# A change to a kernel

A Trainium2 kernel in raw Bass. Each change is traced through the code before it is run; then its result is given, and at the end why.

## The inputs

From the reference program:

~~~python
D_MODEL = 1024
BATCH = 1
SEQ = 256
DEPTH = 2
HEAD_DIM = 64
RET_HEADS = 4
RET_DK = 64
RET_DV = 128
DIL_HEADS = 4
SB_HEADS = 4
MIX_WIDTH = RET_HEADS * RET_DV + DIL_HEADS * HEAD_DIM + SB_HEADS * HEAD_DIM
IN_SIZES = (RET_HEADS * RET_DK, RET_HEADS * RET_DK, RET_HEADS * RET_DV, RET_HEADS * RET_DV,
            DIL_HEADS * HEAD_DIM, DIL_HEADS * HEAD_DIM, DIL_HEADS * HEAD_DIM,
            SB_HEADS * HEAD_DIM, SB_HEADS * HEAD_DIM, SB_HEADS * HEAD_DIM)
IN_WIDTH = sum(IN_SIZES)
D_FF = 2816
BLOCK = 128
RET_CHUNK = 128
WINDOWS = (128, 512, 2048)
DILATIONS = (1, 4, 16)
ROPE_THETA = 10000.0
ALPHA = (2.0 * DEPTH) ** 0.25
BETA = (8.0 * DEPTH) ** -0.25
LN_EPS = 1e-5
GN_EPS = 1e-6
FFN_RES = 0.5
N_MOD = 9
GRID_W = 64
CTX_LEN = 256
N_Q_HEADS = 8
N_KV_HEADS = 2
ATTN_WIDTH = N_Q_HEADS * HEAD_DIM
KV_WIDTH = N_KV_HEADS * HEAD_DIM
Q_BLOCK = 128
POOL_WINDOWS = (2, 4, 8, 16)
N_POOL_GROUPS = 4
POOL_GROUP_DIM = 128
CONV_WIDTH = D_MODEL
CONV_K = 3
def setup_inputs(seed=0):
    out = dict(first_inputs(seed))
    for name, value in second_inputs(seed + 1).items():
        if name != "x":
            out[name + "_2"] = value
    return out
def setup_inputs(seed=0):
    import zlib
    import numpy as np
    out = dict(_drawn_inputs(seed))
    spreads = {}
    factors = {'b_ada': 5.326,
     'ctx_2': 8.0,
     'c_ctx_2': 5.193,
     'b_mod_2': 8.0,
     'q_norm_g_2': 8.0,
     'k_norm_g_2': 8.0,
     'pool_scale_2': 8.0}
    for name, (base, spread) in spreads.items():
        noise = np.random.default_rng([zlib.crc32(name.encode()), seed]).standard_normal(out[name].shape)
        drawn = base * np.exp(spread * noise) if base else spread * noise
        out[name] = __import__('jax').numpy.asarray(drawn.astype(out[name].dtype))
    for name, factor in factors.items():
        out[name] = (out[name] * factor).astype(out[name].dtype)
    return out
~~~

## The kernel

This version passes the check below. Parts that the changes do not touch are left out, as marked.

~~~python
from contextlib import ExitStack
import numpy as np
import concourse.bass as bass
from concourse import mybir
F32 = mybir.dt.float32
R32 = mybir.dt.float32r
ALU = mybir.AluOpType
ACT = mybir.ActivationFunctionType
AX_X = mybir.AxisListType.X
P = 128
S = 256
TT = S // P
# ... lines 13 to 107 left out
def build(nc, A, out):
    with ExitStack() as ctx:
# ... lines 110 to 169 left out
        psum = ctx.enter_context(nc.psum_tensor("psum", [P, 8, 512], F32))
# ... lines 171 to 290 left out
        m_pe = steps("mixer_pe", "p30 p31 p40 p41 p50 qk2 p51 qk3 p00 qk4 qk5 A0 p01 A1 B0 p10 C0 A2 B1 p11 C1 A3 B2 p20 C2 "
                     "qk0 qk1 B3 A4 C3 A5 C4 C5 p21 out".split())
        m_act = steps("mixer_act", "ev30 ev31 ev40 ev41 ev50 qk2 ev51 ev00 qk4 exp0 ev01 ln1 PT0 ev10 exp2 a1 ev11 PT2 ln3 "
                      "ev20 qk0 a3 gn_sqrt ev21 silu_g".split())
        m_dve = steps("mixer_dve", "rot1 qk3 qk5 max0 p0 na1 rot0 lk1 max2 s1 y0 am1 p2 y1 na3 lk3 y2 qk1 s3 r4 am3 r5 y3 "
                      "gn_var y".split())
# ... lines 297 to 323 left out
        before = {}
# ... lines 325 to 334 left out
        def expert_landed(layer, s, e, first):
            return e * 32 + (slot_landed(f"moe{layer}", s) - (32 if KC - SPARE <= s < KC and not first else 0))
        block = ctx.enter_context(nc.Block())
        @block.sync
        def _(sp):
            def mod_bias_row(job, first=False):
                if not first:
# ... lines 342 to 399 left out
            for l in range(LAYERS):
                ffn_stream(l, 0)
                def mix_chunks(first, end):
                    for n in range(first, end):
# ... lines 404 to 521 left out
        def _(pool):
# ... lines 523 to 553 left out
            def set_cond(job, first=False):
                if not first:
# ... lines 556 to 603 left out
        def _(pe):
            ident = K["ident"]
            def keep_running(bank, n):
                for _ in range(n):
                    pe.matmul(psum[:, bank, 0:256], ident[:, :], K["ones"][:, :].unsqueeze(1).to_broadcast([P, 2, P]),
                              start=True, stop=True, skip_group_check=True)
            def mod_quarter(job, done, c, bank=6, first=None):
                if c == 0:
                    if first is None:
                        pe.wait_ge(mod_taken, job)
                    pe.wait_ge(cond_set, done + 1)
                if first is None:
# ... lines 616 to 618 left out
                w = W_mod[:, c % 2, :] if first is None else first_mod[4 * job + c]
# ... lines 620 to 648 left out
            def turn_tiles(first, waits=None):
                for t in range(TT):
                    if waits:
                        keep_running(0 if t else 7, waits[t])
                    turn_tile(first + t, t)
                if waits:
                    keep_running(0, waits[2])
# ... lines 656 to 716 left out
            def mixer(l):
# ... lines 718 to 731 left out
                def row_sum(n):
                    mod_sum(l * JOBS_LAYER + (FIRST_JOBS + PAIRS + n), MIX_BANK[n], mix_acc[n])
                def heads_turned(g, bank):
                    kind, hb = g // 2, g % 2
                    for n, col in enumerate((QCOL[kind], KCOL[kind])):
                        for t in range(TT):
                            ins = pe.transpose(psum[:, bank, S * n + P * t:S * n + P * t + P],
                                               proj[:, t, col + P * hb:col + P * hb + P], ident[:, :])
                    ins.then_inc(m_pe.sig(f"qk{g}"), 1)
                def scores(b):
                    kind, hb = ATT[b]
                    for hh in range(2):
                        q, k_ = qm[:, NH * kind + 2 * hb + hh, :], kT[:, 2 * kind + hb, :]
                        bk = psum[:, 4 + 2 * (b % 2) + hh, :]
                        if kind == DIL:
                            pe.matmul(bk[:, 0:P], q[:, 0:P], k_[:, 0:P], start=True, stop=True)
                            ins = pe.matmul(bk[:, P:3 * P], q[:, P:S], k_[:, :], start=True, stop=True)
                        else:
                            pe.matmul(bk[:, 0:S], k_[:, 0:P], q[:, :], start=True, stop=True)
                            ins = pe.matmul(bk[:, S:3 * P], k_[:, P:S], q[:, P:S], start=True, stop=True)
                    ins.then_inc(m_pe.sig(f"A{b}"), 1)
                def second(b):
                    kind, hb = ATT[b]
                    bk = psum[:, 4 + 2 * (b % 2):6 + 2 * (b % 2), :]
                    if kind == DIL:
                        pe.wait_ge(m_dve.s, m_dve.at(f"p{b}", l))
                        for hh in range(2):
                            for c in range(3):
                                ins = pe.transpose(bk[:, hh, P * c:P * c + P], att[b % 2][:, hh, P * c:P * c + P], ident[:, :])
                    else:
                        pe.wait_ge(m_dve.s, m_dve.at(f"lk{b}", l))
                        for hh in range(2):
                            lk = stb_z[:, hh, :]
                            pe.matmul(bk[:, hh, 0:3 * P], K["later"][:, :], lk, start=True, stop=False, skip_group_check=True)
                            ins = pe.matmul(bk[:, hh, P:S], K["ones"][:, :], lk[:, S:3 * P], start=False, stop=True,
                                            skip_group_check=True)
                    ins.then_inc(m_pe.sig(f"B{b}"), 1)
                def values(b):
                    kind, hb = ATT[b]
                    if kind == DIL:
                        pe.wait_ge(m_act.s, m_act.at(f"PT{b}", l))
                    elif kind == STB:
                        pe.wait_ge(m_dve.s, m_dve.at(f"am{b}", l))
                    else:
                        pe.wait_ge(m_dve.s, m_dve.at(f"r{b}", l))
                    for hh in range(2):
                        h, w = 2 * hb + hh, VW[kind]
                        pT = dil_pT[:, hh, :] if kind == DIL else att[b % 2][:, hh, :]
                        v = proj[:, :, VCOL[kind] + w * h:VCOL[kind] + w * h + w]
                        if kind == RET:
                            o = [psum[:, t, w * h:w * h + w] for t in range(TT)]
                        else:
                            o = [psum[:, 1 + kind, S * t + w * h:S * t + w * h + w] for t in range(TT)]
                        pe.matmul(o[0], pT[:, 0:P], v[:, 0, :], start=True, stop=True)
                        pe.matmul(o[1], pT[:, P:S], v[:, 0, :], start=True, stop=False)
                        ins = pe.matmul(o[1], pT[:, S:3 * P], v[:, 1, :], start=False, stop=True)
                    ins.then_inc(m_pe.sig(f"C{b}"), 1)
                project(3, 0, 4)
                project(3, 1, 5)
                project(4, 0, 6)
                row_sum(0)
                project(4, 1, 7)
                pe.wait_ge(m_act.s, m_act.at("ev30", l))
                project(5, 0, 4)
                row_sum(1)
                pe.wait_ge(m_act.s, m_act.at("ev40", l))
                pe.wait_ge(m_dve.s, m_dve.at("rot1", l))
                heads_turned(2, 6)
                pe.wait_ge(m_act.s, m_act.at("ev31", l))
                project(5, 1, 5)
                pe.wait_ge(m_act.s, m_act.at("ev41", l))
                heads_turned(3, 7)
                project(0, 0, 0)
                row_sum(2)
                pe.wait_ge(m_act.s, m_act.at("ev51", l))
                heads_turned(4, 6)
                pe.wait_ge(m_dve.s, m_dve.at("qk3", l))
                heads_turned(5, 7)
                scores(0)
                project(0, 1, 1)
# ... lines 812 to 817 stand in the diff
                values(0)
                scores(2)
                second(1)
                pe.wait_ge(m_act.s, m_act.at("ev01", l))
                project(1, 1, 1)
                pe.wait_ge(mod_taken, l * JOBS_LAYER + (FIRST_JOBS + 2 * PAIRS - 2))
                values(1)
                scores(3)
                second(2)
                pe.wait_ge(m_act.s, m_act.at("ev10", l))
                project(2, 0, 0)
                pe.wait_ge(m_dve.s, m_dve.at("y0", l))
                values(2)
                pe.wait_ge(m_dve.s, m_dve.at("rot0", l))
                heads_turned(0, 4)
                heads_turned(1, 5)
                pe.wait_ge(m_act.s, m_act.at("ev11", l))
                row_sum(3)
                second(3)
                pe.wait_ge(m_act.s, m_act.at("qk0", l))
# ... lines 838 to 843 stand in the diff
                pe.wait_ge(mod_taken, l * JOBS_LAYER + (FIRST_JOBS + 2 * PAIRS - 1))
                values(4)
                values(5)
                project(2, 1, 4)
                keep_running(7, 8)
                turn(y_tok, lambda t: (m_dve.s, m_dve.at("y", l)))
                turned(l * 4 + 2)
                times_rows(uT, lambda u: slot(MIX_IN_USES + u), lambda: row_sum(4)).then_inc(m_pe.sig("out"), 1)
            for job in range(FIRST_JOBS):
                for c in range(4):
                    if 4 * job + c == 6:
                        pe.wait_ge(s_const, 16 * (len(CONSTS) - len(MIXER_ONLY)))
                        turn_tiles(1)
                        keep_running(3, 9)
                    if 4 * job + c == 7:
                        keep_running(3, 2)
                    mod_quarter(job, job, c, bank=job, first=job)
            for job in range(FIRST_JOBS):
                pe.wait_ge(mod_taken, job + 1)
                for h in range(2):
                    ins = pe.matmul(psum[:, 2, 8 * job + h:8 * job + 8:2], first_row[job][:, P * h:P * h + P], ident[:, 0:97:32],
                                    start=True, stop=True)
            ins.then_inc(pe_cols, 1)
            keep_running(3, 12)
            for l in range(LAYERS):
                if l:
                    turn_tiles(6 * l + 1, (15, 8, 5))
                turned(l * 4)
                ffn(l, 0)
                turn_tiles(6 * l + 3, (11, 8, 3))
                turned(l * 4 + 1)
                mixer(l)
                turn_tiles(6 * l + 5, (0, 11, 5))
                turned(l * 4 + 3)
                ffn(l, 1)
            turn(ctx_tok, lambda t: (s_ctx, 16))
            pe.wait_ge(tr_act, 10)
            def in_slot(phase, s):
                pe.wait_ge(landed[s], slot_landed(phase, s))
                return s
            for t in range(TT):
                turn_tile(13 + t, t)
                s = in_slot("in", MIXIN_S[2]) if t == 0 else MIXIN_S[2]
                if t == 0:
                    pe.wait_ge(pn_var, 11)
                for kc in range(KC):
                    ins = pe.matmul(psum[:, t, 0:256], ctx_uT[:, kc, P * t:P * t + P], part(W[:, s, :], 0, KC, 256)[:, kc, :],
                                    start=(kc == 0), stop=(kc == KC - 1))
                ins.then_inc(m2_pe.sig(f"c{t}"), 1)
            turned(9)
            for t, b in ((0, 0), (0, 1), (1, 0), (1, 1), (0, 2), (1, 2)):
                if t == 0 and b < 2:
                    pe.wait_ge(m2_act.s, m2_act.at(f"c{b}"))
                for n, g in enumerate(((0, 1), (2,), (3, 4))[b]):
                    s = in_slot("in", MIXIN_S[g]) if t == 0 else MIXIN_S[g]
                    for kc in range(KC):
                        ins = pe.matmul(psum[:, 3 * t + b, 256 * n:256 * n + 256], uT[:, kc, P * t:P * t + P],
                                        part(W[:, s, :], 0, KC, 256)[:, kc, :], start=(kc == 0), stop=(kc == KC - 1))
                ins.then_inc(m2_pe.sig(f"p{t}{b}"), 1)
            pe.wait_ge(m2_act.s, m2_act.at("p12"))
            pe.wait_ge(m2_dve.s, m2_dve.at("rope"))
            for n, src in enumerate((ctx_kv[:, 0, 0:P], ctx_kv[:, 1, 0:P], proj2[:, 0, 512:640], proj2[:, 1, 512:640])):
                ins = pe.transpose(psum[:, 4, P * n:P * n + P], src, ident[:, :])
            ins.then_inc(m2_pe.sig("kT"), 1)
            for j in range(4):
                for t in range(TT):
                    c = S * (j % 2) + P * t
                    ins = pe.transpose(psum[:, 5 + j // 2, c:c + P], proj2[:, t, P * j:P * j + P], ident[:, :])
            ins.then_inc(m2_pe.sig("q"), 1)
            pe.wait_ge(s_const2, 16 * len(CONSTS2))
            for i in range(2):
                for g in (2 * i, 2 * i + 1):
                    for t in range(TT):
                        ins = pe.matmul(psum[:, 2 + i, S * (g % 2):S * (g % 2) + S], proj2[:, t, 768 + P * g:768 + P * g + P],
                                        pool_c[:, g, t, :], start=(t == 0), stop=(t == TT - 1))
                ins.then_inc(m2_pe.sig(f"pool{i}"), 1)
            pe.wait_ge(m2_act.s, m2_act.at("q"))
            pe.wait_ge(m2_dve.s, m2_dve.at("q"))
            def qk2(n):
                h, t = n // 2, n % 2
                pe.matmul(psum[:, 4 + n % 2, :], qm[:, 2 * (h % 4) + h // 4, P * t:P * t + P], kT2[:, :],
                          start=True, stop=True).then_inc(m2_pe.sig(f"S{n}"), 1)
            def prob_turned(n):
                pe.wait_ge(m2_act.s, m2_act.at(f"e{n}"))
                for c in range(4):
                    ins = pe.transpose(psum[:, 6 + n % 2, P * c:P * c + P], prob[:, n % 2, P * c:P * c + P], ident[:, :])
                ins.then_inc(m2_pe.sig(f"T{n}"), 1)
            qk2(0)
            qk2(1)
            for i in range(2):
                pe.wait_ge(m2_dve.s, m2_dve.at(f"pool{i}"))
                for g in (2 * i, 2 * i + 1):
                    ins = pe.matmul(psum[:, 2 + i, S * (g % 2):S * (g % 2) + S], w_grp[:, g, :], pooledT[:, g, :],
                                    start=True, stop=True)
                ins.then_inc(m2_pe.sig(f"grp{i}"), 1)
            prob_turned(0)
            qk2(2)
            for n in range(16):
                h, t = n // 2, n % 2
                if n < 15:
                    prob_turned(n + 1)
                pe.wait_ge(m2_act.s, m2_act.at(f"PT{n}"))
                kv = 128 + HD * (h // 4)
                for c, v in enumerate((ctx_kv[:, 0, kv:kv + HD], ctx_kv[:, 1, kv:kv + HD],
                                       proj2[:, 0, 512 + kv:512 + kv + HD], proj2[:, 1, 512 + kv:512 + kv + HD])):
                    ins = pe.matmul(psum[:, t, HD * h:HD * h + HD], probT[:, n % 2, P * c:P * c + P], v,
                                    start=(c == 0), stop=(c == 3))
                ins.then_inc(m2_pe.sig(f"V{n}"), 1)
                if n < 13:
                    qk2(n + 3)
            pe.wait_ge(m2_dve.s, m2_dve.at("y"))
            for b in range(2):
                for q in range(2):
                    for t in range(TT):
                        c = P * (2 * b + q)
                        ins = pe.transpose(psum[:, 4 + b, S * q + P * t:S * q + P * t + P], proj2[:, t, c:c + P], ident[:, :])
                ins.then_inc(m2_pe.sig(f"yT{b}"), 1)
            pe.wait_ge(m2_act.s, m2_act.at("yT0"))
            pe.wait_ge(m2_dve.s, m2_dve.at("yT1"))
            times_rows(uT, lambda u: in_slot("out", MIXOUT_S[u])).then_inc(m2_pe.sig("out"), 1)
            def experts(layer):
                for t in range(TT):
                    if t:
                        keep_running(1, 4)
                    turn_tile(15 + 4 * layer + t, t)
                    if t:
                        keep_running(1, 3)
                        turned(10 + 2 * layer)
                    for kc in range(KC):
                        if t == 0:
                            turned_first(10 + 2 * layer, kc)
                        ins = pe.matmul(psum[:, 0, EXPERTS * t:EXPERTS * t + EXPERTS], uT[:, kc, P * t:P * t + P],
                                        part(w_router[:, layer, :], 0, KC, EXPERTS)[:, kc, :], start=(kc == 0), stop=(kc == KC - 1))
                ins.then_inc(r_pe.sig("logits"), 1)
                keep_running(1, 4)
                pe.wait_ge(r_dve.s, r_dve.at("aff", layer))
                for t in range(TT):
                    ins = pe.transpose(psum[0:EXPERTS, 5, P * t:P * t + P], routeT[:, t, EXPERTS:2 * EXPERTS], ident[:, :])
                ins.then_inc(r_pe.sig("affT"), 1)
                keep_running(1, 13)
                pe.wait_ge(r_dve.s, r_dve.at("slot", layer))
                for t in range(TT):
                    ins = pe.transpose(psum[:, 5, EXPERTS * t:EXPERTS * t + EXPERTS], route[0:EXPERTS, 3, P * t:P * t + P],
                                       ident[0:EXPERTS, 0:EXPERTS])
                ins.then_inc(r_pe.sig("slotT"), 1)
                keep_running(1, 2)
                pe.wait_ge(r_dve.s, r_dve.at("sel", layer))
                for kc in range(KC):
                    for t in range(TT):
                        ins = pe.matmul(psum[:, kc, 0:FEW], x_tok[:, t, P * kc:P * kc + P], sel[:, t, 0:FEW],
                                        start=(t == 0), stop=(t == TT - 1))
                    ins.then_inc(r_pe.sig(f"g{kc}"), 1)
                pe.wait_ge(r_act.s, r_act.at("g6", layer))
                pe.wait_ge(r_dve.s, r_dve.at("g7", layer))
                def gate_up(e, first=False, extra=False):
                    pe.wait_ge(e_set, e + (EXPERTS * layer + 1))
                    for b in range(KC):
                        if extra and b < SPARE:
                            pe.wait_ge(spare_landed[b], 32 * layer + 32)
                            w = part(spare[b], 0, 2, 4, 256) if b < 6 else spare[b].rearrange("p (g q) n -> p g q n", g=2)
                        else:
                            s = b if first else ring_slot(b)
                            pe.wait_ge(landed[s], expert_landed(layer, s, e, first))
                            w = part(W[:, s, :], 0, 2, 4, 256)
                        for q in range(4):
                            ins = pe.matmul(psum[32 * q:32 * q + 32, 4, :].rearrange("p (g n) -> p g n", g=2),
                                            xe_now[:, b, :], w[:, :, q, :], start=(b == 0), stop=(b == KC - 1),
                                            skip_group_check=True)
                        ins.then_inc(e_pe.sig(f"k{b}"), 1)
                def gates_turned():
                    for t in range(TT):
                        ins = pe.transpose(psum[:, 7, P * t:P * t + P], G_now[:, t, :], ident[:, :])
                    ins.then_inc(e_pe.sig("gT"), 1)
                def gather_rest(kc):
                    if kc >= 4:
                        pe.wait_ge(*((r_dve.s, r_dve.at(f"s{kc - 4}", layer)) if kc % 2 else (r_act.s, r_act.at(f"s{kc - 4}", layer))))
                    for t in range(TT):
                        ins = pe.matmul(psum[:, kc % 4, FEW:512], x_tok[:, t, P * kc:P * kc + P], sel[:, t, FEW:512],
                                        start=(t == 0), stop=(t == TT - 1))
                    ins.then_inc(r_pe.sig(f"s{kc}"), 1)
                def hidden_turned(e):
                    pe.wait_ge(e_dve.s, e_dve.at("h", e + EXPERTS * layer))
                    for j in range(2):
                        ins = pe.transpose(psum[:, 5, P * j:P * j + P], e_h[:, P * j:P * j + P], ident[:, :])
                    ins.then_inc(e_pe.sig("hT"), 1)
                def down(e, first=False):
                    pe.wait_ge(e_act.s, e_act.at("hT", e + EXPERTS * layer))
                    for c in range(KC):
                        s = KC + c // 2
                        if c % 2 == 0:
                            pe.wait_ge(landed[s], expert_landed(layer, s, e, first))
                        for q in range(4):
                            ins = pe.matmul(psum[32 * q:32 * q + 32, 6, 0:256], e_hT[:, c % 2, 32 * (c // 2):32 * (c // 2) + 32],
                                            part(W[:, s, :], 0, 2, D)[:, c % 2, 256 * q:256 * q + 256],
                                            start=(c == 0), stop=(c == KC - 1), skip_group_check=True)
                        if c % 2:
                            ins.then_inc(e_pe.sig(f"d{c // 2}"), 1)
                def added(e, first=False):
                    E = e + EXPERTS * layer
                    pe.wait_ge(e_act.s, e_act.at("R", E))
                    pe.wait_ge(e_dve.s, e_dve.at("R", E))
                    if first:
                        pe.wait_ge(r_act.s, r_act.at("s6", layer))
                        pe.wait_ge(r_dve.s, r_dve.at("s7", layer))
                    for tt in range(TT):
                        for h in range(2):
                            ins = pe.matmul(psum[:, 2 * tt + h, :], GT[:, P * tt:P * tt + P], R[:, 512 * h:512 * h + 512],
                                            start=first, stop=True, skip_group_check=True)
                        ins.then_inc(e_out, 1)
                def expert_end(e):
                    gates_turned()
                    hidden_turned(e)
                    down(e)
                    added(e)
                gate_up(0, first=True)
                gates_turned()
                hidden_turned(0)
                down(0, first=True)
                gate_up(1, extra=True)
                pe.wait_ge(r_dve.s, r_dve.at("rest", layer))
                for kc in range(KC):
                    gather_rest(kc)
                added(0, first=True)
                expert_end(1)
                with pe.Fori(2, EXPERTS) as e:
                    gate_up(e)
                    expert_end(e)
            experts(0)
            turn_tiles(17, (11, 8, 5))
            turned(11)
            for fb in range(KC):
                if fb >= 2:
                    pe.wait_ge(cv_dve.s, cv_dve.at(f"f{fb - 2}"))
                for n, p in ([(n, p) for p in range(3) for n in range(3)] if fb == 0 else
                             [(n, p) for n in range(3) for p in range(3)]):
                    at = 3 * fb + n
                    if p == 0:
                        pe.wait_ge(conv_high, at + 1)
                    if p == 1 and at == 0:
                        pe.wait_ge(u_low, 5)
                    if p == 2:
                        pe.wait_ge(conv_low, at + 1)
                    w = conv_lo[n] if p == 2 else conv_hi[at % 5]
                    u = u_lo if p == 1 else u_hi
                    o = psum[:, 4 + 2 * (fb % 2) + n // 2, S * (n % 2):S * (n % 2) + S]
                    for kc in range(KC):
                        ins = pe.matmul(o, w[:, kc, :], u[:, kc, :], start=(n != 1 and p == 0 and kc == 0),
                                        stop=(p == 2 and kc == KC - 1), skip_group_check=True)
                    if (n, p) == (0, 2):
                        ins.then_inc(cv_pe.sig(f"f{fb}a"), 1)
                ins.then_inc(cv_pe.sig(f"f{fb}"), 1)
            keep_running(0, 6)
            pe.wait_ge(cv_dve.s, cv_dve.at("f7"))
            times_rows(conv_yT, lambda u: in_slot("cout", u)).then_inc(cv_pe.sig("out"), 1)
            experts(1)
        @block.scalar
        def _(act):
            copy = ACT.Identity
            def mod_row(job, row=mod_out):
                act.wait_ge(mod_taken, job + 1)
                act.dma_start(mod_rows[ds(job, 1), :].rearrange("a (h n) -> (a h) n", h=4), row[0:97:32, :]
                              ).then_inc(mod_stored, 16)
            def turn(inst):
                for b in range(2):
                    act.wait_ge(tr_pe, inst * 4 + (b + 1))
                    for q in range(2):
                        ins = act.activation(uT[:, 2 * b + q, :], psum[:, 4 + b, S * q:S * q + S], copy)
                ins.then_inc(tr_act, 1)
            def turn_tiles(inst, s, split=False):
                act.wait_ge(tr_pe, inst * 4 + 3)
                for kc in range(KC // 2):
                    src = psum[:, 6, P * kc:P * kc + P]
                    ins = act.activation(uT[:, kc, P:S], src, copy, bias=u_shift[:, kc:kc + 1], scale=u_scale[:, kc:kc + 1])
                if split:
                    act.drain()
                    ins = act.activation(u_hi[:, 0:4, :], uT[:, 0:4, :], copy)
                ins.then_inc(tr_act, 1)
            def turn_first(inst, s):
                act.wait_ge(cols_ready, s + 1)
                for kc in range(KC):
                    if kc % 4 == 0:
                        act.wait_ge(tr_pe, inst * 4 + kc // 4 + 1)
# ... lines 1126 to 1395 left out
        def _(dve):
# ... lines 1397 to 1583 left out
            def mixer(l):
                if l == 0:
                    dve.wait_ge(s_mixer_const, 16 * len(MIXER_ONLY))
                def mixer_blocks(n, first=0, end=KC):
                    job = l * JOBS_LAYER + (FIRST_JOBS + PAIRS + n)
                    mod_blocks(job, job - FIRST_JOBS - (1 if n in (1, 2) else 0), first, end, mix_acc[n])
# ... lines 1590 to 1984 left out
~~~

## The check

Each version is built for the chip and then run in the instruction-level simulator with its race detector on. The run must end, and the outputs must be finite and agree with the reference within bounds. A version can fail by a data race, a semaphore race, a deadlock, NaN or inf, wrong values, a read of memory that it has not written, or a refusal by the build. The simulator fills memory that was never written with NaN and refuses most reads of bytes that still belong to an earlier tile.

## Change 1, to the kernel above

~~~diff
--- before.py
+++ after.py
@@ -812,6 +812,7 @@
                 pe.wait_ge(m_act.s, m_act.at("qk4", l))
                 pe.wait_ge(m_dve.s, m_dve.at("qk5", l))
                 scores(1)
+                keep_running(2, 6)
                 second(0)
                 pe.wait_ge(m_act.s, m_act.at("ev00", l))
                 project(1, 0, 0)
@@ -838,6 +839,7 @@
                 pe.wait_ge(m_dve.s, m_dve.at("qk1", l))
                 scores(4)
                 pe.wait_ge(m_dve.s, m_dve.at("y1", l))
+                keep_running(6, 3)
                 values(3)
                 scores(5)
                 pe.wait_ge(m_act.s, m_act.at("ev20", l))
~~~

### Trace

1. Hunk 1 adds `keep_running(2, 6)` between `scores(1)` and `second(0)`: six matmuls into `psum[:, 2, 0:256]`, bank 2, all 128 partitions, `start=True`, no increment. Hunk 2 adds `keep_running(6, 3)` between the `y1` wait and `values(3)`: three matmuls into `psum[:, 6, 0:256]`, bank 6. Neither adds a semaphore, tag or shape.

2. Operand legality. `keep_running` uses `ident[:, :]` as stationary operand and `K["ones"]` broadcast to [P, 2, P], so 256 fp32 columns, 1 KiB, inside one 2 KiB bank. The passing code makes such calls in the prologue, where the constants are waited for with `s_const`. The mixer comes after that wait on the same engine. Legality and operand initialization close there.

3. Hunk 1, attention outputs in bank 2. The names `p0`, `PT0` and `p2` show blocks 0 and 2 as DIL; `am1` and `am3` show 1 and 3 as STB; `r4` and `r5` show 4 and 5 as RET. `heads_turned` takes `g // 2` as kind, and groups 0 and 1 are turned late for blocks 4 and 5, so RET = 0, DIL = 1, STB = 2. `values(0)` and `values(2)` therefore write `psum[:, 1 + kind, ...]` = bank 2. Both follow the new call, and each output group starts with `start=True`. In this layer no attention output lies in bank 2 yet, so none is overwritten.

4. Hunk 1, other tenants. Does a row sum lie in bank 2? `row_sum(n)` writes `MIX_BANK[n]`, whose values are left out. The new call stands before the `p0` wait of `second(0)` and before the `PT0` wait of `values(0)`, so it has less ordering behind it than the original first write. `project(0, 0, 0)`, `project(0, 1, 1)`, `scores(0)` in banks 4 and 5, and `scores(1)` in banks 6 and 7 do not touch bank 2. The row-sum question cannot be settled from printed lines and no fault is claimed here.

5. Hunk 2, last writer of bank 6. `scores(3)` writes `4 + 2 * (3 % 2) + hh` = banks 6 and 7. After `lk3`, `second(3)` writes `bk = psum[:, 6:8, :]`: for hh = 0 bank 6, columns 0:384 with `K["later"]`, then columns 128:256 are accumulated with `K["ones"]`. It then increments `B3`. Thus bank 6 columns 0:256 hold live cumulative sums for block 3.

6. What stands between `second(3)` and the new call? In order: wait `qk0` on ACT, wait `qk1` on DVE, `scores(4)` (4 % 2 = 0, banks 4 and 5), wait `y1` on DVE, then `keep_running(6, 3)`. Could one of these waits prove that bank 6 was read?
   - DVE step order is `... y1 na3 lk3 y2 qk1 s3 r4 am3 r5 y3`. `y1` precedes even `lk3`, which feeds `second(3)`. `qk1` precedes `s3` and `am3`.
   - ACT step order is `... PT2 ln3 ev20 qk0 a3 gn_sqrt`. `qk0` precedes `a3`.
   The steps on DVE and ACT named for block 3 that can follow `B3` are `s3`, `a3`, `am3` and `y3`, and all lie after the counts waited for. The body of `s3` is left out, but the result of `B3` can only be of use to `values(3)` through one of these.

7. What did the earlier code rely on? `values(3)` begins with `pe.wait_ge(m_dve.s, m_dve.at("am3", l))`, and the next writer of banks 6 and 7 is `scores(5)` after it. That wait protects block 3's sums. The new matmuls are issued before it. Does TensorE's in-order execution help? The PSUM page of the Trainium skill states that matmuls complete in program order, which orders the new writes after `second(3)` but says nothing of a reader on VectorE or ScalarE.

8. Layer 0 by hand. TensorE passes `qk1`, runs `scores(4)`, passes `y1` at once because that count is older, and issues three 256-column matmuls. DVE, having finished `qk1`, takes up `s3` once `B3` is met. Nothing orders `s3`'s PSUM read with the three writes. Either the read overlaps them in bank 6, which the same page describes as a bank collision between two engines, or a late read finds the product of identity and ones, which is 1.0, in columns 0:256 instead of the sums. Layer 1 repeats it with counts raised by the layer.

9. Does the dummy write leave harm for later tenants? `scores(5)` overwrites bank 6 with `start=True`, and `project(2, 1, 4)` uses bank 4. No further fault there. No semaphore is incremented, so no deadlock or semaphore race arises.

10. Ranking. The bank 6 overwrite is an unordered write against the block 3 reader on every schedule, in both layers. Wrong values could follow from the same overwrite, but the race detector should report the unordered pair first. Bank 2 remains an unsettled lesser risk of the same class. The forecast is a data race on PSUM bank 6 between `keep_running(6, 3)` and the consumer of `B3`.

Verdict before the run: it fails with a data race (chance of passing: 4 in 100).

### Result

The version failed with a data race.

~~~text
PsumBankConflict: PSUM bank conflict (core 0): DVE READ(psum) and the earlier PE WRITE(psum) both use PSUM bank 6, partitions 0-31, and nothing orders them: the earlier instruction is PE instruction #1680 and engine DVE is only synchronized with PE instructions through #1673.
Prior Instruction I-2035 :  PE Matmult out=[dt.float32@psum_set+3072:[[4096, 128], [1, 256]]] in=[dt.float32@k_ones_set:[[128, 128], [0, 2], [1, 128]], dt.float32@k_ident_set:[[128, 128], [1, 128]]] start_tensor_calc=True stop_tensor_calc=True tile_size=(128, 128) tile_position=(0, 0) 
Current Instruction I-7436 : DVE TensorTensor wait:S[mixer_pe]>=28 out=[dt.float32@tmp_set:[[2048, 128], [1024, 2], [1, 384]]] in=[dt.float32@tmp_set:[[2048, 128], [1024, 2], [1, 384]], dt.float32@psum_set+3072:[[4096, 128], [512, 2], [1, 384]]] op=AluOpType.add  update:S[mixer_dve]++1
~~~

## Trying a fix

Steps 6 to 8 found it: PE #1680 is the third matmul of `keep_running(6, 3)`; the DVE read, released at `mixer_pe` 28, which is `B3`, knows PE only through #1673. The repair needs a free bank: after `y1`, bank 3 likely is, since `values(3)` reuses it.

~~~diff
--- before.py
+++ after.py
@@ -840,5 +840,5 @@
                 scores(4)
                 pe.wait_ge(m_dve.s, m_dve.at("y1", l))
-                keep_running(6, 3)
+                keep_running(3, 3)
                 values(3)
                 scores(5)
~~~

Bank 6 keeps block 3's sums until `am3`. Bank 3 held `values(1)`, whose reader is likely `y1`, already waited for; `values(3)` later starts its own groups there with `start=True`. Counts are unchanged. The remaining risk is a left-out reader of bank 3 that only `am3` orders, such as a row sum; the `mod_taken` waits make that unlikely. Bank 2 raised no conflict before this message. Chance of passing: 90 in 100.

The patched version passed the check.

The run confirms that three dummy matmuls in bank 3 pass at the same place, with the bank 2 call kept; the patched version was not run on a chip. The patch cures the fault and gives up no part of the change. That `y1` is bank 3's last reader, and that no row sum is live there, were guesses at left-out lines; the pass agrees with them but does not show which step reads the bank.

## Why change 1 failed

Accesses by two engines to one PSUM bank and quadrant must be ordered; the rule comes from the message and from the PSUM page of the Trainium skill. Before the change, the `am3` wait inside `values(3)` kept the next write to banks 6 and 7, in `scores(5)`, behind the DVE read.

A chip could be harmed too: for overlapping accesses the page gives `PSUM_COLLISION` with wrong reads, and a late read would find 1.0 instead of sums in columns 0:256 (not run).

The trace in hindsight. The forecast was right, by the right cause. Steps 5 to 7 decided it. Step 6 inferred the reader because the body of `s3` is left out; the printed add over 384 columns of two banks, waiting for the 28th `m_pe` name, supports it. The either-or in step 8 leaves out a third timing: a read that ends before the dummy writes begin gets the right sums, but nothing assures it.

Step 4 left bank 2 open because the values of `MIX_BANK` are not printed. The patched version keeps `keep_running(2, 6)` and passes, so the check accepts that call. This does not settle the chip.

To carry over. When dummy matmuls are added to keep TensorE busy, find the last live contents of their PSUM bank and check that a wait already passed on TensorE covers their final reader. A wait inside the following call comes too late.
